# A change to a kernel

A Trainium2 kernel in Tile. Each change is traced through the code before it is run; then its result is given, and at the end why.

## The inputs

From the reference program:

~~~python
D_MODEL = 1024
BATCH = 1
SEQ = 256
DEPTH = 1
CHUNK = 64
A_HEADS = 8
A_LATENT = 128
IDX_HEADS = 8
IDX_DIM = 64
TOPK_KEYS_MAX = 256
A_QBLOCK = 64
REL_BUCKETS = 32
REL_MAX_DIST = 128
SSM_D_INNER = 1024
SSM_HEADDIM = 64
SSM_HEADS = SSM_D_INNER // SSM_HEADDIM
SSM_GROUPS = 4
SSM_STATE = 128
SSM_CONV = 4
SSM_CONV_DIM = SSM_D_INNER + 2 * SSM_GROUPS * SSM_STATE
DT_MIN = 0.001
DT_MAX = 0.1
N_EXPERTS = 32
TOPK_EXPERTS = 4
D_FF_EXPERT = D_MODEL
SWIGLU_LIMIT = 7.0
SWIGLU_ALPHA = 1.702
MOE_BLOCK = 256
DEEPNORM_ALPHA = (2.0 * DEPTH) ** 0.25
DEEPNORM_BETA = (8.0 * DEPTH) ** -0.25
LN_EPS = 1e-5
IN_SPLITS = (A_HEADS * A_LATENT, A_LATENT, IDX_HEADS * IDX_DIM, IDX_DIM, IDX_HEADS,
             SSM_D_INNER, SSM_CONV_DIM, SSM_HEADS, D_MODEL, D_MODEL)
D_IN_PROJ = sum(IN_SPLITS)
kernel_name = "hybrid_dsa_ssd_moe_streaming_block"
~~~

The reference program's inputs, by name, type and shape:

~~~text
x: float32 [1, 256, 1024]
c: float32 [1, 1024]
w_mod: float32 [1, 1024, 6144]
b_mod: float32 [1, 6144]
w_in: float32 [1, 1024, 6872]
kv_norm_w: float32 [1, 128]
idx_k_norm_w: float32 [1, 64]
idx_k_norm_b: float32 [1, 64]
rel_bias: float32 [32, 8]
conv_w: float32 [1, 4, 2048]
conv_b: float32 [1, 2048]
dt_bias: float32 [1, 16]
a_log: float32 [1, 16]
d_skip: float32 [1, 16]
ssm_norm_w: float32 [1, 1024]
w_proj_a: float32 [1, 1024, 1024]
w_proj_b: float32 [1, 1024, 1024]
w_out: float32 [1, 1024, 1024]
ln1_g: float32 [1, 1024]
ln1_b: float32 [1, 1024]
w_router: float32 [1, 1024, 32]
b_router: float32 [1, 32]
w1: float32 [1, 32, 1024, 2048]
b1: float32 [1, 32, 2048]
w2: float32 [1, 32, 1024, 1024]
b2: float32 [1, 32, 1024]
ln2_g: float32 [1, 1024]
ln2_b: float32 [1, 1024]
~~~

## The kernel

This version passes the check below. Parts that the changes do not touch are left out, as marked.

~~~python
import math
from contextlib import ExitStack
import numpy as np
import concourse.bass as bass
import concourse.tile as tile
from concourse import mybir
from concourse._compat import with_exitstack
F32 = mybir.dt.float32
F32R = mybir.dt.float32r
BF = mybir.dt.bfloat16
I32 = mybir.dt.int32
AF = mybir.ActivationFunctionType
OP = mybir.AluOpType
AX = mybir.AxisListType
PSUM = bass.MemoryType.PSUM
P = 128
D = 1024
S = 256
KD = 8
NH = 8
NE = 32
EPS = 1e-5
SWIGLU_LIMIT = 7.0
SWIGLU_ALPHA = 1.702
ALPHA = 2.0 ** 0.25
BIG = 1e30
GONE = -3e38
C_Q, C_KV, C_IQ, C_IK, C_Z, C_XBC, C_DT, C_GA, C_GB = 0, 1024, 1152, 1664, 1736, 2760, 4808, 4824, 5848
UNIT = 2048
RING_A = 4
RING_B = 9
RING_C = 4
EARLY = 4
F1 = F2 = F3 = F5 = 1
F4 = 2
F6 = 0
F7 = 1
F8 = 1
F9 = ()
DQ = 2
UG = (1, 3, 5)
SPL = 0
HW = {1: 2, 2: 2, 3: 2, 4: 6}
WARM = [0, 4, 16, 8, 1]
NA = 512
NB = 768
MARK = 0
MSB = (1, 3, 5, 6, 7)
MSZ = (0, 1, 2)
MSF = (1, 2, 3, 4, 5)
MSG = (0, 1, 2)
W512 = 5
T = 32
M = 64
FULL = 160
LATE = 2
def shape_constants():
    p = np.arange(P)
    f32 = np.float32
    ident = np.eye(P, dtype=f32)
# ... lines 61 to 67 stand in the diff
    adm = np.zeros((P, S), f32)
    adm[:64, 192:] = -BIG
    cst = np.concatenate([ident, trs, iota, fold, tri, tgt, adm, mask3], axis=1).astype(f32)
    rel = np.arange(384) - 255
    half, max_exact = 16, 8
    n = np.abs(rel)
    large = np.full(n.shape, max_exact, np.int64)
    for b in range(1, 9):
        large = np.where(n.astype(np.float64) ** 2 >= 64.0 * 2.0 ** b, max_exact + b, large)
    large = np.minimum(large, half - 1)
    bucket = (rel > 0) * half + np.where(n < max_exact, n, large)
    oh = (np.arange(32)[:, None] == bucket[None, :]).astype(f32)
    return {"cst": np.ascontiguousarray(cst), "t5": np.ascontiguousarray(oh)}
@with_exitstack
def kernel_body(ctx, tc, A, out, dbg=None):
    nc = tc.nc
    mm = nc.tensor.matmul
    tr = nc.tensor.transpose
    act = nc.scalar.activation
    V = nc.vector
    G = nc.gpsimd
    def dump(name, ap):
        if dbg is not None and (dbg is True or name in dbg):
            t = nc.dram_tensor("dbg_" + name, ap.shape, ap.dtype, kind="ExternalOutput").ap()
            nc.sync.dma_start(t, ap)
    def flat(ap):
        return ap.rearrange("p a b -> p (a b)")
    const = ctx.enter_context(tc.tile_pool(name="const", bufs=1))
    ring_a = ctx.enter_context(tc.tile_pool(name="ring_a", bufs=1))
    ring_b = ctx.enter_context(tc.tile_pool(name="ring_b", bufs=1))
    dram = ctx.enter_context(tc.tile_pool(name="dram", bufs=1, space=bass.MemoryType.DRAM))
    mstack = ExitStack()
    mgp = mstack.enter_context(tc.tile_pool(name="mgp", bufs=1, side="right"))
    fstack = ExitStack()
    fp = fstack.enter_context(tc.tile_pool(name="front", bufs=1))
    ps = fstack.enter_context(tc.tile_pool(name="fps", bufs=1, space=PSUM))
    def ring_tile():
        return ring_a.tile([P, UNIT], F32, name="wa", bufs=RING_A)
    last_ins, last_slab = [None], []
    def load_rows(src, tile_fn=ring_tile):
        r, n = src.shape[0] // P, src.shape[1]
        v = tile_fn()[:, :r * n].rearrange("p (a n) -> p a n", n=n)
        last_ins[0] = nc.sync.dma_start(v, src.rearrange("(a p) n -> p a n", p=P)).ins.name
        return v
    def bcast_rows(src, parts):
        n = src.shape[-1]
        return src.rearrange("(o n) -> o n", o=1).to_broadcast([parts, n])
# ... lines 115 to 128 stand in the diff
    b1s = const.tile([96, 2048], BF, name="b1s")
    mod_d = dram.tile([3, 4, 512], F32, name="mod_d")
    epst = const.tile([P, 1], F32, name="epst")
    V.memset(epst, EPS)
    identb = const.tile([P, P], BF, name="identb")
    V.tensor_copy(identb, ident)
    zb = const.tile([P, P], BF, name="zb")
    G.memset(zb, 0.0)
    onesb = const.tile([P, P], BF, name="onesb")
    G.memset(onesb, 1.0)
    def cut(k):
        return slice(k * P, (k + 1) * P)
    def ln_stats(pool, src, n):
        nch = (n + 511) // 512
        st = pool.tile([P, nch, 6], F32, name="ln_st", bufs=2)
        for i in range(nch):
            V.bn_stats(out=st[:, i, :], in_=src[:, i * 512:min(n, (i + 1) * 512)])
        mv = pool.tile([P, 4], F32, name="ln_mv", bufs=4)
        V.bn_aggr(out=mv[:, 0:2], in_=st)
        act(mv[:, 2:3], mv[:, 1:2], AF.Sqrt, bias=epst)
        V.reciprocal(out=mv[:, 3:4], in_=mv[:, 2:3])
        return mv[:, 0:1], mv[:, 3:4]
    def b8f(nm, dt=F32):
        return ring_b.tile([P, UNIT], dt, name=nm, tag="wb", bufs=RING_B)
    def b8(nm, dt=F32):
        return b8f(nm, dt).rearrange("p (k s) -> p k s", k=KD)
    def w512(nm):
        return fp.tile([P, 512], F32, name=nm, tag="w512", bufs=W512)
    def w256(nm):
        return fp.tile([P, S], F32, name=nm, tag="w256", bufs=4)
    def pj():
        return ps.tile([P, 512], F32, name="pj", bufs=3)
    def pm():
        return ps.tile([P, 512], F32, name="pm", bufs=3)
    def ptr():
        return ps.tile([P, 512], F32, name="ptr", bufs=2)
    ones = fp.tile([P, P], F32, name="ones")
    G.memset(ones, 1.0)
    crow = w512("crow")[0:8, 0:P]
    nc.scalar.dma_start(crow, A["c"].rearrange("o (a b) -> (o a) b", b=P))
    prmT = fp.tile([P, 104], F32, name="prmT")
    cT = fp.tile([P, KD], F32, name="cT")
# ... lines 171 to 184 left out
    def mod_step_v(part, k):
# ... lines 186 to 194 left out
        if k == KD - 1:
# ... lines 196 to 199 left out
    def mod_step(part, k, w=None):
# ... lines 201 to 203 left out
        for j in range(4):
            mm(mps[part][32 * j:32 * j + 32, :], lhsT=cT[:, k:k + 1].to_broadcast([P, 32]),
               rhs=w[:, 0, j * 512:(j + 1) * 512], start=(k == 0), stop=(k == KD - 1), skip_group_check=True)
    def mod_done(part):
        mrow = bms.pop()
        V.tensor_tensor(mrow, mps[part], mrow, op=OP.add)
# ... lines 210 to 231 left out
    def mod_half_step(o, q, w, dq=0):
        for a in range(2):
            k = 2 * q + a
            for i in range(2):
                j = 2 * a + i
                mm(o[32 * j:32 * j + 32, :], lhsT=cT[:, k:k + 1].to_broadcast([P, 32]), rhs=w[:, a, i, :],
                   start=(q == (0 if a == 0 else dq)), stop=(q == 3), skip_group_check=True)
    def mod_half_done(h, o, bm):
        V.tensor_tensor(bm, o, bm, op=OP.add)
# ... lines 241 to 250 left out
    def warm(o, n, prev=None):
        for _ in range(n):
            i = mm(o, lhsT=zb, rhs=identb[:, None, :].to_broadcast([P, 4, P]), start=True, stop=True, skip_group_check=True)
# ... lines 254 to 261 left out
    def w_parts():
        return [mgp.tile([P, KD * P], F32R, name=nm, bufs=3) for nm in ("wh", "wl")]
# ... lines 264 to 268 left out
    def half_prod(t, h, parts, ns=(0, 1, 2)):
        wh, wl = parts
        for n, (w, u) in enumerate(((wh, uTh), (wh, uTl), (wl, uTh))):
            if n not in ns:
                continue
            for i in range(4):
                k = 4 * h + i
                for a in range(2):
                    mm(t[:, a * S:(a + 1) * S], lhsT=w[:, i, a * P:(a + 1) * P], rhs=u[:, k, :],
                       start=False, stop=(k == KD - 1 and n == 2), skip_group_check=True)
    xt = [pj(), pj(), pj(), pm()]
    for t in xt:
        mm(t, lhsT=zb, rhs=identb[:, None, :].to_broadcast([P, 4, P]), start=True, stop=False, skip_group_check=True)
    mwa = []
    for q in range(4):
        mwa.append(mod_half_load(0, q))
        if q < 2:
            nc.sync.dma_start(x_t[:, q, :], A["x"][0, q * P:(q + 1) * P, :])
    bmh = [mod_half_bias(0)]
    small = nc.sync.dma_start
# ... lines 289 to 299 left out
    x_load(0, 2)
    mwb = [mod_half_load(1, q) for q in range(2)]
    xn = b8f("xn").rearrange("p (a b) -> p a b", a=2)
    xnT = b8("xnT")
    for tt in range(2):
        mu, rs = ln_stats(fp, x_t[:, tt, :], D)
        V.tensor_scalar(xn[:, tt, :], x_t[:, tt, :], mu, rs, op0=OP.subtract, op1=OP.mult)
    def x_turn(kps):
        for kp in kps:
            t = ptr()
            for a in range(2):
                for tt in range(2):
                    k = 2 * kp + a
                    j = tr(t[:, a * S + tt * P:a * S + (tt + 1) * P], xn[:, tt, k * P:(k + 1) * P], ident)
            v = flat(xnT[:, 2 * kp:2 * kp + 2, :])
            if kp % 2:
                V.tensor_copy(v, t)
            else:
                act(v, t, AF.Copy)
        return j
    x_turn(range(2))
    wh0, wl0 = (v.rearrange("p (k m) -> p k m", k=4) for v in w_parts())
    act(wh0, xw[0, 0], AF.Copy)
    mod_half_done(0, mph, bmh[0])
    wik = b8f("wik")[:, 0:KD * 112].rearrange("p (k n) -> p k n", k=KD)
    G.memset(wik[:, :, 72:96], 0.0)
    dtb = fp.tile([P, 2], F32, name="dtb")
    relb = fp.tile([32, NH], F32, name="relb")
    t5 = b8f("t5")[0:32, 0:384]
    cst2 = fp.tile([P, 512], F32, name="cst2")
    cst3 = b8f("cst3")[:, 0:384]
    kvw = fp.tile([P, P], F32, name="kvw")
    ikw = fp.tile([P, 2, 64], F32, name="ikw")
    dskip = fp.tile([P, 8], F32, name="dskip")
    dsr = A["d_skip"][0].rearrange("(o b t) -> t o b", o=1, t=2)
    def small_a():
        small(wik[:, :, 0:72], w_in[:, C_IK:C_IK + 72].rearrange("(k p) n -> p k n", p=P))
        small(wik[:, :, 96:112], w_in[:, C_DT:C_DT + 16].rearrange("(k p) n -> p k n", p=P))
        small(dtb[96:112, 0:1], A["dt_bias"][0].rearrange("(a o) -> a o", o=1))
        small(dtb[96:112, 1:2], A["a_log"][0].rearrange("(a o) -> a o", o=1))
# ... lines 340 to 348 stand in the diff
        for hf in range(2):
            small(dskip[64 * hf:64 * hf + 64, :], dsr[hf].to_broadcast([64, 8]))
    tri = cst2[:, 0:128]
    tgt = cst2[:, 128:256]
    adm = cst2[:, 256:512]
    mask3 = cst3
    def split_w(src, m=P):
        wh, wl = (v[:, 0:KD * m].rearrange("p (k m) -> p k m", k=KD) for v in w_parts())
        spl_n[0] += 1
        split(src, wh, wl, G if spl_n[0] % 2 == 0 else V)
        return wh, wl
    def prod(o, src, xh, xl, m=P, parts=None):
        wh, wl = parts or split_w(src, m)
        for k in range(KD):
            for i, (a, b) in enumerate(((wh, xh), (wh, xl), (wl, xh))):
                mm(o, lhsT=a[:, k, :], rhs=b[:, k, :], start=(k == 0 and i == 0), stop=(k == KD - 1 and i == 2),
                   skip_group_check=True)
    def slab(c0, n=256):
        return load_rows(w_in[:, c0:c0 + n])
    def pair(w, mid=None):
        t = pj()
        for a in range(2):
            prod(t[:, a * S:(a + 1) * S], w[:, :, a * P:(a + 1) * P], uTh, uTl)
            if mid and a == 0:
                mid()
        return t
    uTh, uTl = b8("uTh", F32R), b8("uTl", F32R)
    parts0 = wh0, wl0
    def modulate_u(h, parts=None, prev=None):
        for k in range(4 * h, 4 * h + 4):
            sc, sh = modT[:, 8 + k:9 + k], modT[:, k:k + 1]
            if k in (2, 5):
                V.tensor_scalar(uTh[:, k, :], xnT[:, k, :], sc, sh, op0=OP.mult, op1=OP.add)
            else:
                i = act(uTh[:, k, :], xnT[:, k, :], AF.Identity, bias=sh, scale=sc)
                if prev:
                    after(i, prev.ins.name)
                    prev = None
            u = w256("u")
            V.tensor_scalar(u, xnT[:, k, :], sc, sh, op0=OP.mult, op1=OP.add)
# ... lines 389 to 423 left out
    small(prm[0:64, :], A["conv_w"][0].rearrange("t (a b) -> (t a) b", b=P))
    small(prm[64:80, :], A["conv_b"][0].rearrange("(a b) -> a b", b=P))
    small(prm[80:88, :], A["ssm_norm_w"][0].rearrange("(a b) -> a b", b=P))
# ... lines 427 to 432 left out
    V.tensor_scalar(flat(x_t), flat(x_t), ALPHA, None, op0=OP.mult)
# ... lines 434 to 436 left out
    xs = b8("xs")
    bc = b8("bc")
    def conv_block(b, t):
        o = (xs if b < 8 else bc)[:, b % 8, :]
# ... lines 441 to 455 left out
    def rel_bias():
        rps = pm()
        relw = fp.tile([32, P], F32, name="relw")
        V.tensor_copy(relw.rearrange("p (h i) -> p h i", h=NH), relb.unsqueeze(2).to_broadcast([32, NH, 16]))
# ... lines 460 to 463 left out
        nc.scalar.dma_start(r_d[:, :, 0:384], rsb.unsqueeze(1).to_broadcast([P, 8, 384]))
# ... lines 465 to 475 left out
    act(flat(xs), flat(xs), AF.Silu)
# ... lines 477 to 497 left out
    V.reciprocal(out=dtmp[:, 2, :], in_=dtmp[:, 2, :])
# ... lines 499 to 511 left out
    for tt in range(2):
# ... lines 513 to 526 left out
    for tt in range(2):
# ... lines 528 to 532 left out
    for i, tt in enumerate((0, 1, 1)):
# ... lines 534 to 543 left out
    dump("xs", xs)
    dump("bc", bc)
    xdt = b8f("xdt").rearrange("p (a b) -> p a b", a=2)
    for tt in range(2):
        for hf in range(2):
            t = ptr()
            for i in range(4):
                tr(t[:, i * P:(i + 1) * P], xs[:, hf * 4 + i, tt * P:(tt + 1) * P], ident)
            V.tensor_tensor(xdt[:, tt, hf * 512:(hf + 1) * 512].rearrange("p (h d) -> p h d", d=64),
                            t.rearrange("p (h d) -> p h d", d=64),
                            dtT[:, tt, hf * 8:(hf + 1) * 8].unsqueeze(2).to_broadcast([P, 8, 64]), op=OP.mult)
# ... lines 555 to 576 left out
    def b1_split():
        f = w512("b1f")
        nc.sync.dma_start(f, A["b1"][0].rearrange("e (q c) -> (e q) c", c=512))
# ... lines 580 to 588 left out
    def kv_chain(tt):
# ... lines 590 to 596 left out
        V.reciprocal(out=st[:, 3:4], in_=st[:, 2:3])
# ... lines 598 to 604 left out
        V.tensor_scalar(wq[:, tt, :], t[:, 64:72], float(np.float32(8.0 ** -0.5)), 0.125, op0=OP.mult, op1=OP.mult)
# ... lines 606 to 608 left out
        V.tensor_tensor(ikx[:, 1:3, :], ikx[:, 0:1, :].to_broadcast([P, 2, 64]), ikw[:, 1:2, :].to_broadcast([P, 2, 64]),
# ... lines 610 to 623 left out
        (V if pr in F9 else G).tensor_tensor(yv, yv, zt, op=OP.mult)
    cbs, lms = {}, {}
    def ssd_a(b):
# ... lines 627 to 634 left out
        for hh in range(2):
# ... lines 636 to 638 left out
            mm(r[:, 0:384], lhsT=sel3[:, h:h + 1].to_broadcast([96, P]), rhs=c3, start=False, stop=True,
               skip_group_check=True)
            lm = fp.tile([P, 384], F32, name="lm", bufs=3)
            for i, bias in enumerate((ncs[:, 0, h:h + 1], suf[:, h:h + 1], ncs[:, 1, h:h + 1])):
# ... lines 643 to 645 left out
    def ssd_b(b):
# ... lines 647 to 654 left out
        V.scalar_tensor_tensor(yT[:, b, :], xs[:, b, :], dskip[:, b:b + 1], yps[:, 0:S], op0=OP.mult, op1=OP.add)
    msteps = [(part, k) for part in (1, 2) for k in range(KD)]
    mdone = []
    def m_step():
        if mdone:
            mod_done(mdone.pop())
        if msteps:
# ... lines 662 to 665 left out
            if k == KD - 1:
# ... lines 667 to 753 left out
        V.reciprocal(out=rst, in_=rst)
        obr[0] = rst
    def ob_out(p):
        t = pm()
        for i in range(2):
            g = 2 * p + i
            mm(t[:, i * S:(i + 1) * S], lhsT=ident[:, 32 * g:32 * g + 1].to_broadcast([P, P]), rhs=obr[0],
# ... lines 761 to 766 left out
    def p_gate(cg, pr, mid=None):
        t = pair(slab(cg + pr * 256), mid)
        sg = w512("sg")
        act(sg, t, AF.Sigmoid)
        sgs[cg, pr] = sg
    mob = b8("mob")
    mgTh = mgp.tile([P, UNIT], F32R, name="mgTh", tag="mgT1").rearrange("p (k s) -> p k s", k=KD)
    mgTl = mgp.tile([P, UNIT], F32R, name="mgTl", tag="mgT2").rearrange("p (k s) -> p k s", k=KD)
    def p_merge(cg, pr):
        wp, xh, xl = ("w_proj_b", obTh, obTl) if cg == C_GB else ("w_proj_a", oaTh, oaTl)
        w = load_rows(A[wp][0][:, pr * 256:(pr + 1) * 256])
# ... lines 778 to 782 left out
        sg = sgs[cg, pr]
        mo = flat(mob[:, 2 * pr:2 * pr + 2, :])
        if cg == C_GB:
            V.tensor_tensor(mo, sg, t, op=OP.mult)
        else:
            V.tensor_tensor(sg, sg, t, op=OP.mult)
            V.tensor_tensor(mo, mo, sg, op=OP.add)
            split(mo, flat(mgTh[:, 2 * pr:2 * pr + 2, :]), flat(mgTl[:, 2 * pr:2 * pr + 2, :]))
    PTs, lgs = {}, {}
    def att_a(tt, hg):
# ... lines 793 to 803 left out
        V.tensor_tensor(lgv, lgv, scos[tt][:, None, :].to_broadcast([P, per, nk]), op=OP.add)
        sm = fp.tile([P, 3, 4], F32, name="sm", bufs=2)
        V.tensor_reduce(out=sm[:, 0, 0:per], in_=lgv, axis=AX.X, op=OP.max, negate=True)
        for i in range(per):
            act(lgv[:, i, :], lgv[:, i, :], AF.Exp, bias=sm[:, 0, i:i + 1], accum_out=sm[:, 1, i:i + 1])
        V.reciprocal(out=sm[:, 2, 0:per], in_=sm[:, 1, 0:per])
        V.tensor_tensor(lgv, lgv, sm[:, 2, 0:per].unsqueeze(2).to_broadcast([P, per, nk]), op=OP.mult)
# ... lines 811 to 814 left out
        if tt not in PTs:
# ... lines 816 to 877 left out
    w1, w2 = A["w1"][0], A["w2"][0]
    wt = {}
    nl = [0]
    def load_b2():
        wt["b2"] = ring2()[0:32, 0:D]
        nc.sync.dma_start(wt["b2"], A["b2"][0])
    def load_fin():
        wt["fin"] = ring2()[0:3, 0:D]
        for r, v in enumerate((mod_rows(2, 2)[0:1, :], A["ln2_g"], A["ln2_b"])):
            nc.sync.dma_start(wt["fin"][r:r + 1, :], v)
    def load_unit(i, blk):
        e, j = divmod(i, 12)
        if j < KD:
# ... lines 891 to 895 left out
        elif e < NE - 1:
            q = j - KD
            wt[i] = load_rows(w2[e, q * 256:(q + 1) * 256, :], ring2)
        else:
            nh, kg = divmod(j - KD, 2)
            wt[i] = load_rows(w2[e, kg * 512:(kg + 1) * 512, nh * 512:(nh + 1) * 512], ring2)
    loads = [lambda blk, i=i: load_unit(i, blk) for i in range(12 * NE)]
    loads.insert(12 * (NE - 1), lambda blk: load_fin())
    loads.insert(12 * (NE - 2), lambda blk: load_b2())
    def load_more(n, blk=None):
        for _ in range(n):
            if loads:
                loads.pop(0)(blk)
# ... lines 909 to 911 left out
    wrt = rwt[:, 0:S].rearrange("p (k e) -> p k e", k=KD)
    wrm = lnp.tile([P, KD, NE], F32, name="wrm")
    nc.scalar.dma_start(wrt, A["w_router"][0].rearrange("(k p) e -> p k e", p=P))
    ws = rwt[:, 256:384].rearrange("p (j e) -> p j e", j=4)
    wsb = lnp.tile([P, 4, NE], F32, name="wsb")
    wv4 = rwt[:, 384:416].rearrange("p (j k) -> p j k", j=4)
    sc2 = const.tile([P, KD], F32, name="sc2")
    sh2 = modT[:, 24:32]
    brb = rwt[:, 416:448]
    nc.scalar.dma_start(brb, bcast_rows(A["b_router"][0], P))
    gbr = w256("gbr")[0:16, 0:P]
    for i, nm in enumerate(("ln1_g", "ln1_b")):
        nc.scalar.dma_start(gbr[8 * i:8 * i + 8, :], A[nm][0].rearrange("(k c) -> k c", c=P))
    gbT = prmT[:, 88:104].rearrange("p (g k) -> p g k", g=2)
    def router_weights():
# ... lines 927 to 929 left out
        V.tensor_scalar(sc2, modT[:, 32:40], 1.0, None, op0=OP.add)
        V.tensor_copy(wv4[:, 0, :], sh2)
        V.tensor_copy(wv4[:, 1, :], sc2)
        V.tensor_tensor(wv4[:, 2, :], sc2, gbT[:, 1, :], op=OP.mult)
        V.tensor_tensor(wv4[:, 3, :], sc2, gbT[:, 0, :], op=OP.mult)
        for j in range(4):
            V.tensor_tensor(wrm, wrt, wv4[:, j, :].unsqueeze(2).to_broadcast([P, KD, NE]), op=OP.mult)
            V.tensor_reduce(out=ws[:, j, :], in_=wrm.rearrange("p k e -> p e k"), axis=AX.X, op=OP.add)
        t = pm()
        mm(t[:, 0:4 * NE], lhsT=ones, rhs=flat(ws), start=True, stop=True)
        V.tensor_copy(flat(wsb), t[:, 0:4 * NE])
# ... lines 941 to 959 left out
    def mod_rows(part, j0):
        return mod_d[part, j0:j0 + 2, :].rearrange("(o a) b -> o (a b)", o=1).to_broadcast([P, D])
# ... lines 962 to 964 left out
    nc.scalar.dma_start(l1g, bcast_rows(A["ln1_g"][0], P))
    lo = b8f("lo")
    l1b = lo[:, 0:D]
    nc.scalar.dma_start(l1b, bcast_rows(A["ln1_b"][0], P))
    load_more(EARLY, last_slab[0])
# ... lines 970 to 972 left out
    ps = rstack.enter_context(tc.tile_pool(name="ops", bufs=1, space=PSUM, reuse_waits="tile"))
    l36 = const.tile([P, 2, 36], F32, name="l36")
    mskb = const.tile([P, 2, NE], BF, name="mskb")
    rm8 = const.tile([P, 2, 8], F32, name="rm8")
    for j in range(4):
        G.memset(l36[:, :, 32 + j:33 + j], -(2.0 ** (100 + j)))
    po = [[ps.tile([P, 512], F32, name="po%d%d" % (tt, hf)) for hf in range(2)] for tt in range(2)]
# ... lines 980 to 982 left out
    def out_mm(tt, hf, k, wh, wl, cs=slice(0, 512)):
        ts = slice(tt * P, (tt + 1) * P)
        for i, (x, w) in enumerate(((mgTh, wh), (mgTl, wh), (mgTh, wl))):
            j = mm(po[tt][hf][:, cs], lhsT=x[:, k, ts], rhs=w[:, cs], start=(k == 0 and i == 0),
                   stop=(k == KD - 1 and i == 2), skip_group_check=True)
        return j
    def out_add(tt, hf, eng, cs=slice(0, 512)):
        o = slice(hf * 512 + cs.start, hf * 512 + cs.stop)
        r1 = x_t[:, tt, o]
        tmp = lo[:, D + o.start:D + o.stop]
        V.tensor_tensor(tmp, po[tt][hf][:, cs], g1b[:, o], op=OP.mult)
# ... lines 994 to 996 left out
    xT2 = b8f("x1T").rearrange("p (t k s) -> p t k s", t=2, k=KD)
    lgt = lnp.tile([P, 2, 2, NE], F32, name="lgt")
# ... lines 999 to 1008 left out
    def sa(*a, **k):
        return seq("A", act(*a, **k))
    def spe(f, *a, **k):
        return seq("T", f(*a, **k))
    def dummies(n):
        for _ in range(n):
            spe(mm, pw, lhsT=zb, rhs=identb[:, None, :].to_broadcast([P, 4, P]), start=True, stop=True, skip_group_check=True)
# ... lines 1016 to 1023 left out
    def route_mm(tt, ks):
        for k in ks:
            spe(mm, prt[tt][:, 0:NE], lhsT=xT2[:, tt, k, :], rhs=wrm[:, k, :], start=(k == 0),
                stop=(k == KD - 1), skip_group_check=True)
    def aggr(mv, st):
        sv(V.bn_aggr, out=mv[:, 0:2], in_=st)
        sa(mv[:, 2:3], mv[:, 1:2], AF.Sqrt, bias=epst)
    def stats_rs(mv, nb=True):
        sv(V.reciprocal, out=mv[:, 3:4], in_=mv[:, 2:3])
# ... lines 1033 to 1045 left out
        sv(V.bn_stats, out=stb[tt][:, i, :], in_=x_t[:, tt, i * 512:(i + 1) * 512])
    def logit_a(tt):
        sv(V.scalar_tensor_tensor, lgt[:, tt, 0, :], wsb[:, 3, :], mv1[tt][:, 4:5], wsb[:, 2, :], op0=OP.mult, op1=OP.add)
    def logit_b(tt):
        sv(V.scalar_tensor_tensor, lgt[:, tt, 0, :], prt[tt][:, 0:NE], mv1[tt][:, 3:4], lgt[:, tt, 0, :],
# ... lines 1051 to 1060 left out
    def top4():
        l, m8 = [l36[:, tt, 0:NE] for tt in range(2)], [rm8[:, tt, :] for tt in range(2)]
        rk = [lnp.tile([P, 36], F32, name="rk", bufs=2) for _ in range(2)]
        for tt in range(2):
            sv(V.scalar_tensor_tensor, l[tt], lgt[:, tt, 1, :], mv2[tt][:, 3:4], wsb[:, 0, :], op0=OP.mult, op1=OP.add)
        for tt in range(2):
            sv(V.max, out=m8[tt], in_=l[tt])
        for tt in range(2):
            sv(V.tensor_copy, m8[tt][:, 4:8], l36[:, tt, 32:36])
        for tt in range(2):
            sv(V.match_replace, out=rk[tt], in_to_replace=m8[tt], in_values=l36[:, tt, :], imm_value=GONE)
        for tt in range(2):
            sv(V.tensor_scalar, mskb[:, tt, :], rk[tt][:, 0:NE], -2e38, None, op0=OP.is_lt)
    for hf in range(2):
        wos = []
        for kk in range(2):
            w = load_rows(A["w_out"][0][kk * 512:(kk + 1) * 512, hf * 512:(hf + 1) * 512])
            for a in range(2):
                q = 2 * kk + a
                if hf and q == 3:
# ... lines 1081 to 1085 left out
                split(w[:, a * 2:a * 2 + 2, :], wh, wl, G if hf and a else V)
                wos.append((wh, wl))
                if hf == 0:
                    for i in range(2):
                        for tt in range(2):
                            out_mm(tt, hf, 2 * q + i, wh[:, i, :], wl[:, i, :])
        if hf == 0:
# ... lines 1093 to 1100 left out
    def last_mm(tt, cs):
        for k in range(KD):
            wh, wl = wos[k // 2]
            j = out_mm(tt, 1, k, wh[:, k % 2, :], wl[:, k % 2, :], cs)
        order["T"] = j.ins.name
# ... lines 1106 to 1153 left out
    top4()
    dump("x1", x_t)
    dump("n2", n2)
    rstack.close()
    mstack.close()
    mp = ctx.enter_context(tc.tile_pool(name="moe", bufs=1, side="right", reuse_waits="tile"))
    ps = ctx.enter_context(tc.tile_pool(name="mps", bufs=1, space=PSUM, reuse_waits="tile"))
    load_more(NR - EARLY)
    acc = [[ps.tile([P, 512], F32, name="acc%d%d" % (tt, hf)) for hf in range(2)] for tt in range(2)]
    X = [ps.tile([P, 512], F32, name="px%d" % i) for i in range(2)]
    Y = [ps.tile([P, 512], F32, name="py%d" % i) for i in range(2)]
    gates = mp.tile([P, 2, NE], F32, name="gates")
    posm = mp.tile([P, 2, NE], F32, name="posm")
    gp = mp.tile([P, 2, NE, 3], BF, name="gp")
    cnt = mp.tile([P, NE + 1], I32, name="cnt")
    trsb = mp.tile([P, P], BF, name="trsb")
    G.tensor_copy(trsb, trs)
    selc = mp.tile([96, NE], BF, name="selc")
    for j in range(3):
        G.tensor_copy(selc[32 * j:32 * j + 32, :], ident[0:32, 0:32])
    t = X[0]
    spe(mm, t[:, 0:32], lhsT=trsb, rhs=mskb[:, 0, :], start=True, stop=True, skip_group_check=True)
    spe(mm, t[:, 32:64], lhsT=trsb, rhs=mskb[:, 1, :], start=True, stop=False, skip_group_check=True)
    spe(mm, t[:, 32:64], lhsT=onesb, rhs=mskb[:, 0, :], start=False, stop=True, skip_group_check=True)
    spe(mm, t[:, 64:96], lhsT=onesb, rhs=mskb[:, 0, :], start=True, stop=False, skip_group_check=True)
    spe(mm, t[:, 64:96], lhsT=onesb, rhs=mskb[:, 1, :], start=False, stop=True, skip_group_check=True)
    for tt in range(2):
        for nh in range(2):
            spe(mm, acc[tt][nh], lhsT=zb, rhs=identb[:, None, :].to_broadcast([P, 4, P]), start=True, stop=False,
                skip_group_check=True)
    pw = Y[1]
    dummies(WARM[4])
    sv(V.scalar_tensor_tensor, flat(posm), t[:, 0:64], 1.0, flat(mskb), op0=OP.add, op1=OP.mult)
    most = mp.tile([P, 1], F32, name="most")
    sv(V.tensor_reduce, out=most, in_=t[:, 64:96], axis=AX.X, op=OP.max)
    sv(V.scalar_tensor_tensor, most, t[:, 64:65], float(FULL - M), most, op0=OP.add, op1=OP.max)
    sv(V.tensor_copy, cnt[:, 0:NE], t[:, 64:96])
    sv(V.tensor_copy, cnt[:, NE:NE + 1], most)
    dump("posm", posm)
    dump("cnt", cnt)
# ... lines 1194 to 1205 stand in the diff
    def onehot(oh, e, io, base):
        for tt in range(2):
            if base:
                V.tensor_scalar(oh[:, tt, :], io, float(base), posm[:, tt, e:e + 1], op0=OP.add, op1=OP.is_equal)
# ... lines 1210 to 1223 stand in the diff
        sT, gs = buf("sT" + nm, [2, P], F32R, bufs), buf("gs" + nm, [1], F32, bufs)
        tb = t.bitcast(BF)
        for tt in range(2):
            tr(tb[:, tt * P:(tt + 1) * P], oh[:, tt, :], identb)
        for tt in range(2):
            mm(t[:, 256:259], lhsT=oh[:, tt, :], rhs=gp[:, tt, e, :], start=(tt == 0), stop=(tt == 1),
               skip_group_check=True)
# ... lines 1231 to 1243 stand in the diff
    def first_bias(e, h, m):
        for c in range(4):
            t, j = h[c * m // P], c * m % P
            mm(t[j:j + m, :], lhsT=selc[:, e:e + 1].to_broadcast([96, m]), rhs=b1v[:, :, c * 256:c * 256 + 256],
               start=True, stop=False, skip_group_check=True)
    def first_mm(w, x, h, m, k):
        for c in range(4):
            t, j = h[c * m // P], c * m % P
            mm(t[j:j + m, :], lhsT=x[:, k, 0:m], rhs=w[:, :, c * 256:c * 256 + 256], start=False,
               stop=(k == KD - 1), skip_group_check=True)
    def turn(us, h, a):
        for i, u in enumerate(us):
            for c in range(2):
                tr(h[i][:, cut(c)], u[:, cut(c)], ident)
            act(a[:, i * 256:i * 256 + 256], h[i][:, 0:256], AF.Copy)
    def second_mm(w, y, a, m, k):
        n = P // m
        j = k % n
        c, q = k % 2, k // 2
        b = q // n * 256 + c * P + q % n * m
        mm(y[m * j:m * j + m, :], lhsT=a[:, b:b + m], rhs=w, start=(k < n), stop=(k >= KD - n), skip_group_check=True)
    def w2_part(e, k, nh):
        if e < NE - 1:
            return wt[e * 12 + KD + k // 2][:, k % 2, nh * 512:(nh + 1) * 512]
        return wt[e * 12 + KD + nh * 2 + k // 4][:, k % 4, :]
    def scale_y(y, gs, tag=None):
        v = [wide(nm, F32R) if tag else buf(nm, [512], F32R, 2) for nm in ("yh", "yl")]
        act(v[0], y, AF.Copy, scale=gs)
        V.scalar_tensor_tensor(v[1], y, gs, v[0].bitcast(F32), op0=OP.mult, op1=OP.subtract)
        return v
    def scatter(nh, sT, v):
        for tt in range(2):
            for y in v:
                mm(acc[tt][nh], lhsT=sT[:, tt, :], rhs=y, start=False, stop=False, skip_group_check=True)
    counts, hints = {}, {}
    def load_count(e):
# ... lines 1280 to 1327 stand in the diff
        with tc.If(counts[e] > LOW[p], label="%s%d_%d" % (nm, e, p)):
            if p < 3:
                will(e, nm, p + 1)
            f(e, p, *a)
# ... lines 1332 to 1344 stand in the diff
            nc.sync.dma_start(v, w2[e, q * 256:(q + 1) * 256, :].rearrange("(a p) n -> p a n", p=P))
            for k in range(2 * q, 2 * q + 2):
                for nh in range(2):
                    second_mm(v[:, k % 2, nh * 512:(nh + 1) * 512], y[nh], a, M, k)
        for nh in range(2):
            scatter(nh, sg[0], scale_y(y[nh], sg[1], "t2k"))
    def gate_values():
        for tt in range(2):
# ... lines 1353 to 1366 stand in the diff
        V.tensor_tensor(gr, gr, gp[:, :, :, 1], op=OP.subtract)
        V.tensor_copy(gp[:, :, :, 2], gr)
    st2 = buf("st2", [2, 2, 6])
    def res(tt, hf, eng):
        cs = slice(hf * 512, (hf + 1) * 512)
        tmp = wide("ftmp")
        V.tensor_tensor(tmp, acc[tt][hf], fin[0][:, cs], op=OP.mult)
        eng.tensor_tensor(x_t[:, tt, cs], x_t[:, tt, cs], tmp, op=OP.add)
    def res_stats(tt, hf):
        V.bn_stats(out=st2[:, tt, hf, :], in_=x_t[:, tt, hf * 512:(hf + 1) * 512])
    fin = {}
    def fin_split():
        r, o = wt["fin"], ring2()
        fin[0], fin[1] = o[:, 0:D], o[:, D:2 * D]
        o = ring2()
        fin[2] = o[:, 0:D]
        h = o[:, D:2 * D].bitcast(BF)[0:96, 0:D]
        V.memset(h, 0.0)
        for j in range(3):
            V.tensor_copy(h[32 * j:32 * j + 3, :], r)
            if j < 2:
                V.tensor_tensor(r, r, h[32 * j:32 * j + 3, :], op=OP.subtract)
        fin[3] = h
    def fin_row(i, hf, t):
        cs = slice(hf * 512, (hf + 1) * 512)
        mm(t, lhsT=selc[:, i:i + 1].to_broadcast([96, P]), rhs=fin[3][:, cs], start=True, stop=True,
           skip_group_check=True)
        if hf:
            V.tensor_copy(fin[i][:, cs], t)
        else:
            act(fin[i][:, cs], t, AF.Copy)
    FC = 768, 864
    fmv = [buf("fmv", [6], bufs=2) for _ in range(2)]
    def fin_mv(tt):
        mv = fmv[tt]
        V.bn_aggr(out=mv[:, 0:2], in_=st2[:, tt])
        act(mv[:, 2:3], mv[:, 1:2], AF.Sqrt, bias=epst)
    def fin_a(tt):
        a = x_t[:, tt, 0:FC[tt]]
        V.scalar_tensor_tensor(a, a, fmv[tt][:, 0:1], fin[1][:, 0:FC[tt]], op0=OP.subtract, op1=OP.mult)
    def fin_nb(tt):
        mv = fmv[tt]
        V.reciprocal(out=mv[:, 3:4], in_=mv[:, 2:3])
        V.scalar_tensor_tensor(mv[:, 4:5], mv[:, 0:1], -1.0, mv[:, 3:4], op0=OP.mult, op1=OP.mult)
    def fin_b(tt):
        mv, fc = fmv[tt], FC[tt]
        a, b = x_t[:, tt, 0:fc], x_t[:, tt, fc:]
        act(b, b, AF.Identity, bias=mv[:, 4:5], scale=mv[:, 3:4])
        G.tensor_tensor(b, b, fin[1][:, fc:], op=OP.mult)
        G.tensor_tensor(b, b, fin[2][:, fc:], op=OP.add)
        V.scalar_tensor_tensor(a, a, mv[:, 3:4], fin[2][:, 0:fc], op0=OP.mult, op1=OP.add)
        o = out[0, tt * P:(tt + 1) * P, :]
        (nc.scalar if tt else nc.sync).dma_start(o[:, 0:fc], a)
        nc.sync.dma_start(o[:, fc:], b)
    order_all = ctx.enter_context(tc.manual_schedule())
    xg, hg = {}, {}
    def pair_hots(q):
        hg[q] = buf("hg", [2, 2, M], bufs=2)
        xg[q] = buf("xg", [KD, 2 * M], bufs=2)
        for i in range(2):
            onehot(hg[q][:, :, i, :], 2 * q + i, iota64[:, 0:M], 0)
    def pair_gather(q, half):
        gather(hg[q].rearrange("p t e s -> p t (e s)"), xg[q], 4 * half, Y[0], 2 * M)
    def xs(e):
        o = e % 2 * M
        return xg[e // 2][:, :, o:o + M]
    pair_hots(0)
    pair_gather(0, 0)
    pair_gather(0, 1)
# ... lines 1436 to 1452 stand in the diff
        for k in range(KD):
# ... lines 1454 to 1488 stand in the diff
            dw = ring2()
            worst = nc.values_load(cnt[0:1, NE:NE + 1], min_val=0, max_val=512)
            with tc.If(worst > FULL):
                for i in range(NE):
                    n = nc.values_load(cnt[0:1, i:i + 1], min_val=0, max_val=256)
                    for base in range(FULL if i else M, 256, M):
                        with tc.If(n > base):
                            rest(i, base, dw)
        if e == NE - 3:
            gTs = wide("gTs")[0:32, :]
            b2s = wt["b2"]
            for tt in range(2):
                t = (X[0], Y[0])[tt]
                tr(t[0:32, 0:P], gates[:, tt, :], ident)
                V.tensor_copy(gTs[:, tt * P:(tt + 1) * P], t[0:32, 0:P])
            for tt in range(2):
                for nh in range(2):
                    mm(acc[tt][nh], lhsT=gTs[:, tt * P:(tt + 1) * P], rhs=b2s[:, nh * 512:(nh + 1) * 512], start=False,
                       stop=False, skip_group_check=True)
            load_more(1)
        if e == NE - 2:
# ... lines 1510 to 1525 stand in the diff
    fin_mv(0)
    fin_a(0)
    fin_nb(0)
    res_stats(1, 1)
    fin_mv(1)
    fin_b(0)
    fin_a(1)
    fin_nb(1)
    fin_b(1)
_INS = ['x', 'c', 'w_mod', 'b_mod', 'w_in', 'kv_norm_w', 'idx_k_norm_w', 'idx_k_norm_b', 'rel_bias', 'conv_w', 'conv_b',
        'dt_bias', 'a_log', 'd_skip', 'ssm_norm_w', 'w_proj_a', 'w_proj_b', 'w_out', 'ln1_g', 'ln1_b', 'w_router',
        'b_router', 'w1', 'b1', 'w2', 'b2', 'ln2_g', 'ln2_b']
def build(nc, inputs, dbg=None):
    arrays = {}
    aps = {}
    items = [(n, np.ascontiguousarray(np.asarray(inputs[n]))) for n in _INS] + list(shape_constants().items())
    for name, a in items:
        arrays["in_" + name] = a
        aps[name] = nc.dram_tensor("in_" + name, a.shape, mybir.dt.from_np(a.dtype), kind="ExternalInput").ap()
    out = nc.dram_tensor("out", (1, S, D), F32, kind="ExternalOutput").ap()
    with tile.TileContext(nc) as tc:
        kernel_body(tc, aps, out, dbg)
    return arrays
def kernel(**inputs):
    import concourse.bacc as bacc
    from concourse.bass_utils import run_bass_kernel_spmd
    nc = bacc.Bacc("TRN2", target_bir_lowering=False, num_devices=1)
    arrays = build(nc, inputs)
    r = run_bass_kernel_spmd(nc, [arrays], core_ids=[0])
    return r.results[0]["out"]
~~~

## The check

Each version is built for the chip and then run in the instruction-level simulator with its race detector on. The run must end, and the outputs must be finite and agree with the reference within bounds. A version can fail by a data race, a semaphore race, a deadlock, NaN or inf, wrong values, a read of memory that it has not written, or a refusal by the build. The simulator fills memory that was never written with NaN and refuses most reads of bytes that still belong to an earlier tile. Tile gives a tile its slot at its first write; tiles of one tag take their slots in the order in which the code first writes them, while other ready work may be reordered; a deadlock over slots is found when the kernel is built.

## Change 1, to the kernel above

~~~diff
--- before.py
+++ after.py
@@ -61,7 +61,7 @@
     tri = (p[:, None] <= p[None, :]).astype(f32)
     tgt = (p[:, None] > p[None, :]).astype(f32)
     trs = (p[:, None] < p[None, :]).astype(f32)
-    iota = np.tile(np.concatenate([p % 32 + 1, p % 64 + 1, p + 1]).astype(f32)[None, :], (P, 1))
+    iota = np.tile(np.concatenate([p % 32 + 1, p % 64 + 1]).astype(f32)[None, :], (P, 1))
     fold = (p[:, None] % 32 == np.arange(32)[None, :]).astype(f32)
     causal = np.where(p[:, None] > p[None, :], f32(-2.0 ** 100), f32(0))
     mask3 = np.concatenate([causal, np.zeros((P, P), f32), causal], axis=1)
@@ -115,14 +115,13 @@
     w_mod = A["w_mod"][0]
     w_in = A["w_in"][0]
     b_mod = A["b_mod"][0]
-    cst = const.tile([P, 672], F32, name="cst")
+    cst = const.tile([P, 544], F32, name="cst")
     nc.scalar.dma_start(cst[:, 0:128], A["cst"][:, 0:128])
     ident = cst[:, 0:128]
     trs = cst[:, 128:256]
     iota32 = cst[:, 256:384]
     iota64 = cst[:, 384:512]
-    iota128 = cst[:, 512:640]
-    fold = cst[:, 640:672]
+    fold = cst[:, 512:544]
     x_t = const.tile([P, 2, D], F32, name="x_t")
     n2 = const.tile([P, 2, D], F32, name="n2")
     modT = const.tile([P, 48], F32, name="modT")
@@ -340,9 +339,9 @@
         small(relb, A["rel_bias"])
         small(t5, A["t5"])
     def small_b():
-        small(cst2, A["cst"][:, 672:1184])
-        small(cst3, A["cst"][:, 1184:1568])
-        small(cst[:, 128:672], A["cst"][:, 128:672])
+        small(cst2, A["cst"][:, 544:1056])
+        small(cst3, A["cst"][:, 1056:1440])
+        small(cst[:, 128:544], A["cst"][:, 128:544])
         small(kvw, bcast_rows(A["kv_norm_w"][0], P))
         small(ikw[:, 0, :], bcast_rows(A["idx_k_norm_w"][0], P))
         small(ikw[:, 1, :], bcast_rows(A["idx_k_norm_b"][0], P))
@@ -1194,12 +1193,10 @@
     def buf(nm, shape, dt=F32, bufs=1, tag=None):
         return mp.tile([P] + shape, dt, name=nm, tag=tag or nm, bufs=bufs)
     def wide(nm, dt=F32):
-        return buf(nm, [512], dt, 4, "t2k")
-    def act_tiles(spare):
-        return (wide("go"), wide("so")) if spare else (buf("gu", [512]), buf("sgm", [256]))
+        return buf(nm, [512], dt, 3, "t2k")
     aT = buf("aT", [256])
     aTs = {1: buf("aT1", [256]), 2: buf("aT2", [512]), 3: buf("aT3", [256])}
-    xo = buf("xo", [KD, M])
+    xo, xp = buf("xo", [KD, M]), buf("xp", [KD, T])
     b1v = b1s.rearrange("p (g c) -> p g c", g=2)
     LOW = {1: T, 2: M, 3: 2 * M}
     WIDE = {1: T, 2: M, 3: T}
@@ -1210,14 +1207,14 @@
             else:
                 V.tensor_scalar(oh[:, tt, :], io, posm[:, tt, e:e + 1], None, op0=OP.is_equal)
     def gather(oh, x, k0, t, m):
-        n = 512 // m
+        n = min(512 // m, KD)
         for i in range(n):
             for tt in range(2):
                 mm(t[:, i * m:(i + 1) * m], lhsT=n2[:, tt, cut(k0 + i)], rhs=oh[:, tt, :], start=(tt == 0),
                    stop=(tt == 1), skip_group_check=True)
         ks = slice(k0, k0 + n)
         o = x[:, ks, :]
-        V.tensor_tensor(o, t.rearrange("p (a s) -> p a s", a=n), sc2[:, ks].unsqueeze(2).to_broadcast([P, n, m]),
+        V.tensor_tensor(o, t[:, 0:n * m].rearrange("p (a s) -> p a s", a=n), sc2[:, ks].unsqueeze(2).to_broadcast([P, n, m]),
                         op=OP.mult)
         G.tensor_tensor(o, o, sh2[:, ks].unsqueeze(2).to_broadcast([P, n, m]), op=OP.add)
     def slots(e, oh, t, nm, bufs):
@@ -1231,13 +1228,11 @@
         V.tensor_copy(flat(sT), tb[:, 0:256])
         V.tensor_reduce(out=gs, in_=t[:, 256:259], axis=AX.X, op=OP.add)
         return sT, gs
-    def swiglu(h, spare=False):
-        (gu, sg), w = act_tiles(spare), 256
-        gt, ut = gu[:, 0:w], gu[:, w:2 * w]
-        V.tensor_scalar(gt, h[:, 0:w], SWIGLU_LIMIT, None, op0=OP.min)
-        sg = sg[:, 0:w]
+    def swiglu(h, nm="u"):
+        gt, sg, ut = buf("gt", [256]), buf("sgm", [256]), buf(nm, [256])
+        V.tensor_scalar(gt, h[:, 0:256], SWIGLU_LIMIT, None, op0=OP.min)
         act(sg, gt, AF.Sigmoid, scale=SWIGLU_ALPHA)
-        V.tensor_scalar(ut, h[:, w:2 * w], -SWIGLU_LIMIT, SWIGLU_LIMIT, op0=OP.max, op1=OP.min)
+        V.tensor_scalar(ut, h[:, 256:512], -SWIGLU_LIMIT, SWIGLU_LIMIT, op0=OP.max, op1=OP.min)
         V.scalar_tensor_tensor(ut, ut, 1.0, gt, op0=OP.add, op1=OP.mult)
         V.tensor_tensor(ut, ut, sg, op=OP.mult)
         return ut
@@ -1280,48 +1275,47 @@
         counts[e] = nc.values_load(cnt[0:1, e:e + 1], min_val=0, max_val=256)
         for p in (1, 2, 3):
             hints[e, p] = counts[e] > LOW[p]
-    more, hots = {}, {}
+    more, hots, us = {}, {}, {}
     def put_hot(e, io, base, nm, bufs=1):
         o = buf("hp" + nm, [2, P], BF, bufs)
         onehot(o, e, io, base)
         return o
-    def own_gather(e, g):
-        gather(g, xo, 0, X[1], M)
-    def more_hots(e, base, io, early=False):
-        g = buf("hgo" if early else "hgx", [2, M])
-        onehot(g, e, iota64[:, 0:M], base)
-        return g, put_hot(e, io, base, "o" if early else "x")
-    def more_in(e, hot, nm):
-        g, put = hot
-        own_gather(e, g)
-        return slots(e, put, Y[1], nm, 1)
+    def gather_hot(nm, e, base, m=M):
+        g = buf(nm, [2, m])
+        onehot(g, e, iota64[:, 0:m], base)
+        return g
     def more_first(e, p):
         if p == 1:
             with tc.If(counts[e] > M):
-                more[e, 2] = more_in(e, hots[e, 2], "2")
-            x, h, m = xs(e)[:, :, T:M], (Y[0],), T
+                gather(hots[e], xo, 0, X[0], M)
+            x, h = xs(e)[:, :, T:M], (Y[0],)
+        elif p == 2:
+            with tc.If(counts[e] > LOW[3]):
+                gather(gather_hot("hgx", e, LOW[3], T), xp, 0, X[0], T)
+            x, h = xo, (X[1], Y[1])
         else:
-            if p == 3:
-                more[e, 3] = more_in(e, more_hots(e, LOW[3], iota32), "3")
-            m = WIDE[p]
-            x, h = xo, (X[1], Y[1])[0:m // T]
+            x, h = xp, (Y[0],)
+        m = WIDE[p]
         first_bias(e, h, m)
         for k in range(KD):
             first_mm(wt[e * 12 + k], x, h, m, k)
-        us = [swiglu(t, True) for t in h]
-        if p == 1:
-            more[e, 1] = slots(e, hots[e, 1], Y[1], "1", 1)
-        turn(us, h, aTs[p])
+        us[e, p] = [swiglu(t, "u%d%d" % (p, i)) for i, t in enumerate(h)]
     def more_second(e, p, nhs):
         m = WIDE[p]
+        if nhs[0] == 0:
+            t = (X[1],) if p == 1 else (X[1], Y[1]) if p == 2 else (Y[0],)
+            turn(us[e, p], t, aTs[p])
+            more[e, p] = slots(e, put_hot(e, iota64 if p == 2 else iota32, LOW[p], "o"), X[0] if p == 3 else Y[1],
+                               str(p), 1)
         ys = (X[1], Y[1]) if p == 2 else (X[0], Y[0])
-        v = {}
+        v = None
         for nh in nhs:
             for k in range(KD):
                 second_mm(w2_part(e, k, nh), ys[nh], aTs[p], m, k)
-            v[nh] = scale_y(ys[nh], more[e, p][1], "t2k")
-        for nh in nhs:
-            scatter(nh, more[e, p][0], v[nh])
+            if v:
+                scatter(*v)
+            v = nh, more[e, p][0], scale_y(ys[nh], more[e, p][1], "t2k")
+        scatter(*v)
     def will(e, nm, p=1):
         tc.mark_branch_hint_location("%s%d_%d" % (nm, e, p), hint=hints[e, p], engines=[mybir.EngineType.PE])
     def if_more(e, nm, f, *a, p=1):
@@ -1332,13 +1326,14 @@
             if p < 3:
                 if_more(e, nm, f, *a, p=p + 1)
     def rest(e, base, dw):
-        sg = more_in(e, more_hots(e, base, iota64), "2")
+        gather(gather_hot("hgo", e, base), xo, 0, X[1], M)
+        sg = slots(e, put_hot(e, iota64, base, "o"), Y[1], "2", 1)
         h, a = (X[0], Y[0]), aTs[2]
         first_bias(e, h, M)
         for k in range(KD):
             nc.sync.dma_start(dw, w1[e, cut(k), :])
             first_mm(dw.rearrange("p (g c) -> p g c", g=2), xo, h, M, k)
-        turn([swiglu(t, True) for t in h], h, a)
+        turn([swiglu(t, "u2%d" % i) for i, t in enumerate(h)], h, a)
         y = X[1], Y[1]
         for q in range(4):
             v = dw.rearrange("p (a n) -> p a n", n=D)
@@ -1353,14 +1348,14 @@
             m8 = rm8[:, tt, :]
             nm = buf("rnm", [4], bufs=2)
             V.tensor_scalar(nm[:, 0:1], m8[:, 0:1], -1.0, None, op0=OP.mult)
-            ex = buf("rex", [NE], bufs=2)
+            ex = xo[:, 2, tt * NE:(tt + 1) * NE]
             act(ex, l36[:, tt, 0:NE], AF.Exp, bias=nm[:, 0:1])
             V.tensor_tensor(ex, ex, mskb[:, tt, :], op=OP.mult)
             V.tensor_reduce(out=nm[:, 1:2], in_=ex, axis=AX.X, op=OP.add)
             V.reciprocal(out=nm[:, 2:3], in_=nm[:, 1:2])
             V.tensor_scalar(gates[:, tt, :], ex, nm[:, 2:3], None, op0=OP.mult)
         dump("gates", gates)
-        gr = buf("gr", [2, NE])
+        gr = xo[:, 0:2, 0:NE]
         V.tensor_copy(gp[:, :, :, 0], gates)
         V.tensor_tensor(gr, gates, gp[:, :, :, 0], op=OP.subtract)
         V.tensor_copy(gp[:, :, :, 1], gr)
@@ -1436,17 +1431,14 @@
     late = []
     for e in range(NE):
         last = e == NE - 1
-        if e:
-            load_count(e)
         q = e // 2 + 1
         if q < NE // 2 and e % 2 == 0:
             pair_hots(q)
         put = put_hot(e, iota32 if e else iota64, 0, "", 2)
         h, y, m, a = (X[0],), (X[1], Y[1]), T, aT
         if e:
-            hots[e, 1] = put_hot(e, iota32, T, "f")
-            hots[e, 2] = more_hots(e, M, iota64, True)
-            will(e, "a")
+            if_more(e, "a", more_first)
+            will(e, "b0_" if last else "b")
         else:
             h, m, a = (X[0], Y[0]), M, aTs[2]
         first_bias(e, h, m)
@@ -1454,35 +1446,30 @@
             first_mm(wt[e * 12 + k], xs(e), h, m, k)
             if k == 1 and e == 0:
                 gate_values()
-            if e == 0:
-                load_more(1)
-            if k == 1 and last:
-                for v in late:
-                    scatter(*v)
-                for i in range(3):
-                    for hf in range(2):
-                        fin_row(i, hf, (X[1], Y[1])[hf])
-        us = [swiglu(t, i > 0) for i, t in enumerate(h)]
-        if e:
-            if_more(e, "a", more_first)
-            load_more(KD)
+            load_more(1)
+        ub = [swiglu(t, "u2%d" % i if i else "u") for i, t in enumerate(h)]
+        for v in late:
+            scatter(*v)
+        if last:
+            for i in range(3):
+                for hf in range(2):
+                    fin_row(i, hf, (X[1], Y[1])[hf])
+        elif q < NE // 2:
+            pair_gather(q, e % 2)
+        sT, gs = slots(e, put, Y[1], "", 2)
+        turn(ub, h, a)
         if not last:
             if e:
-                will(e, "b")
-            for v in late:
-                scatter(*v)
-            if q < NE // 2:
-                pair_gather(q, e % 2)
-        sT, gs = slots(e, put, Y[1], "", 2)
-        turn(us, h, a)
-        if not last:
+                if_more(e, "b", more_second, (0, 1))
+            load_count(e + 1)
+            hots[e + 1] = gather_hot("hgo", e + 1, M)
+            will(e + 1, "a")
             for k in range(KD):
                 for nh in range(2):
                     second_mm(w2_part(e, k, nh), y[nh], a, m, k)
+                if k % 2 and not (e == LATE and k == KD - 1):
+                    load_more(1)
             late = [(nh, sT, scale_y(y[nh], gs)) for nh in range(2)]
-            if e:
-                if_more(e, "b", more_second, (0, 1))
-            load_more(3 if e == LATE else 4)
         if e == 0:
             V.tensor_scalar(flat(x_t), flat(x_t), ALPHA, None, op0=OP.mult)
         if e == LATE:
@@ -1510,16 +1497,17 @@
             fin_split()
     e = NE - 1
     for nh in range(2):
+        if nh:
+            will(e, "b1_")
+        if_more(e, "b%d_" % nh, more_second, (nh,))
         for k in range(KD):
             second_mm(w2_part(e, k, nh), y[nh], aT, T, k)
-        will(e, "b%d_" % nh)
-        v = scale_y(y[nh], gs)
-        if_more(e, "b%d_" % nh, more_second, (nh,))
-        scatter(nh, sT, v)
+        scatter(nh, sT, scale_y(y[nh], gs))
         if nh == 0:
             for tt in range(2):
                 res(tt, 0, G)
-                res_stats(tt, 0)
+            res_stats(0, 0)
+    res_stats(1, 0)
     res(0, 1, V)
     res_stats(0, 1)
     res(1, 1, G)
~~~

### Trace

1. The hunks in order.
- Constants: `iota` drops its `p + 1` block; `cst` goes from 672 to 544 columns, and `fold`, `cst2` and `cst3` offsets move.
- `wide` (tag `t2k`) goes from 4 buffers to 3. `act_tiles` goes. `xp` [KD, T] is added beside `xo`.
- `gather` caps `n` at KD. `swiglu` uses tiles `gt`, `sgm` and a named result tile.
- `more_hots`, `more_in` and `own_gather` become `gather_hot`. `more_first` and `more_second` are rearranged, with `us[e, p]` carried between two Ifs.
- `rest` takes its one-hot from tag `hgo`, and `put_hot` from tag `hpo`.
- `gate_values` borrows `xo` for `ex` and `gr`.
- The expert loop runs the extra blocks before the main block, makes `hots[e + 1]` (tag `hgo`) one expert ahead and moves the weight loads. The last expert's second products are reordered.

2. Constants. The widths are ident 128, trs 128, iota 256, fold 32, in all 544. `iota32` at 256:384 and `iota64` at 384:512 are the two kept blocks, and `fold` at 512:544 matches. Then tri and tgt (256) plus adm (256) end at 1056, and mask3 (384) ends at 1440. The three `small_b` slices agree. Line 43's `iota128` has no remaining printed use.

3. `gather`. With m = 128, n = min(4, 8) = 4, as before. With m = 64, n = 8 and the columns are 512. With m = 32, n would be 16 and is now 8, over `t[:, 0:256]`. So `xp` [8, 32] is filled completely, and `xo` [8, 64] too. One bank is used each time, and each column group's two matmuls finish before the next group's start. The operands suit VectorE (one PSUM input) and GpSimd (SBUF only).

4. Slot coverage. `LOW` is 32, 64, 128 and `WIDE` is 32, 64, 32, so the blocks cover 0–32, 32–64, 64–128 and 128–160, with FULL = 160. `hots[e]` has base M = 64 with `iota64`, giving positions 65 to 128; `hgx` has base 128 with 32 columns. `put_hot` uses iota64 for p = 2 and iota32 otherwise. These agree.

5. PSUM in `more_first`. p = 1 gathers into X[0] and computes in Y[0]. p = 2 gathers into X[0] and computes in X[1], Y[1]. p = 3 computes in Y[0] after `swiglu` has read it. The main block then starts X[0]. Are X[1], Y[1] still holding the previous expert's result when p = 2 begins? `late = [(nh, sT, scale_y(y[nh], gs)) ...]` had already moved that into SBUF tiles `yh`, `yl`, two buffers each; only the scatter is deferred. Closed.

6. PSUM in `more_second`. p = 1 transposes into X[1] and puts slots in Y[1], with outputs X[0], Y[0]. p = 2 transposes into both X[1], Y[1], copies out, then slots in Y[1]. p = 3 transposes in Y[0] with slots in X[0], and outputs follow. The main activation has already been copied to `aT` by `turn(ub, h, a)`. Nothing live is overwritten.

7. `t2k` with 3 buffers. For nh = 0, `scale_y` takes two. For nh = 1, the products come first, then `scatter(*v)`, then the next `scale_y`; the tuple is built after that scatter. So at most two are needed plus a freed one. On the last expert, `b0_` scatters nh = 0 before leaving its If, so the same holds; `more[e, p]` and `aTs[p]` persist to `b1_`, with one buffer per tag and no later writer of that tag in between.

8. `us[e, p]`. Tags `u10`, `u20`, `u21`, `u30` are written in the "a" If and read by `turn` in the "b" If with the same counts. In `rest` the tags `u20`, `u21` are written and read within one call, after expert 2's "b" If and before expert 3's "a" If. No tile there outlives its successor.

9. Tag `hgo`, which has `bufs=1` by `buf`'s default. Its writers in program order: at e = 0, `hots[e + 1] = gather_hot("hgo", e + 1, M)` writes hots[1]; at e = 1 hots[1] is read in `gather(hots[e], xo, 0, X[0], M)`, and later hots[2] is written; at e = 2 hots[2] is read, and later hots[3] is written. That alternation needs only one slot.

10. `rest` is called under `if e == LATE:` with LATE = 2; the last context line of that hunk is `if e == LATE:`, and `dw = ring2()` follows it. This stands after the `if not last:` block of e = 2, so hots[3] already occupies the slot. Then `gather(gather_hot("hgo", e, base), xo, 0, X[1], M)` asks for a new `hgo` tile. Is hots[3] finished? Its reader is in `more_first(3, 1)`, traced at e = 3, after `rest`.

11. A release depends on all accessors of a tile, so hots[3]'s slot is freed only after the gather at e = 3. The first write of `rest`'s `hgo` tile needs that slot and comes earlier. Could the e = 3 gather be moved ahead? It lies in an If scheduled as a unit, under `tc.manual_schedule()`, and it follows `rest` in order on X[0] and `xo` too. So the first write in `rest` waits on a reader placed behind it. The previous text had `rest` use `hgx`, distinct from the early `hgo`, so this cycle is new. It does not depend on the counts, since the Ifs are laid out at build time.

12. Other places. `put_hot(..., "o")` in `rest` and in `more_second` is consumed by `slots` at once. `ex = xo[:, 2, ...]` and `gr` use 64 and 32 of 64 columns, at e = 0 before any gather into `xo`. Weight loads: the extra block of expert e now reads `wt[e * 12 + k]` before the main block, so each `load_more(1)` follows that unit's last reader; the second phase loads after odd k, again after both readers. At LATE one load is withheld for `dw`.

13. Weighing. Indices, PSUM use and the other tags close. The `hgo` slot cycle at expert 2 is certain on every schedule and is met while building. The alternative reading, that the slot is handed over and e = 3 reads another tile's bytes, is less fitting, since the slot is held until its last accessor. The forecast is a deadlock over the `hgo` slot, reported by the build.

Verdict before the run: it deadlocks (chance of passing: 5 in 100).

### Result

The version deadlocked.

~~~text
DeadlockException: Deadlock detected!
Tile hgo_4897 (needed by I-4881, BassTileConditionalBlock from kernel.py::1478) is waiting for a slot of tag 'hgo' (without tag= or offset=, a tile's tag is its name) of pool 'moe' (bufs=1); all of that tag's slots are held by hgo_4830.
If the tiles on a line above must be live at the same time, raise bufs= for their tag or give some of them another tag.
  line 1541, in kernel: arrays = build(nc, inputs)
  line 1534, in build: with tile.TileContext(nc) as tc:
~~~

## Why change 1 failed

Another version passed the same check. Against the failing version:

~~~diff
--- before.py
+++ after.py
@@ -1281,7 +1281,7 @@
         onehot(o, e, io, base)
         return o
     def gather_hot(nm, e, base, m=M):
-        g = buf(nm, [2, m])
+        g = buf(nm, [2, M])[:, :, 0:m]
         onehot(g, e, iota64[:, 0:m], base)
         return g
     def more_first(e, p):
@@ -1326,7 +1326,7 @@
             if p < 3:
                 if_more(e, nm, f, *a, p=p + 1)
     def rest(e, base, dw):
-        gather(gather_hot("hgo", e, base), xo, 0, X[1], M)
+        gather(gather_hot("hgx", e, base), xo, 0, X[1], M)
         sg = slots(e, put_hot(e, iota64, base, "o"), Y[1], "2", 1)
         h, a = (X[0], Y[0]), aTs[2]
         first_bias(e, h, M)
~~~

The `moe` pool gives tag `hgo` one slot, because `buf` defaults to `bufs=1`. At expert 2 the loop runs `hots[e + 1] = gather_hot("hgo", e + 1, M)`, which makes `hots[3]`. Its only printed reader is `gather(hots[e], xo, 0, X[0], M)` in `more_first`, reached at e = 3.

Under `if e == LATE:` with `LATE = 2`, which comes before that reader, `rest` calls `gather(gather_hot("hgo", e, base), xo, 0, X[1], M)`. Its first write needs the held slot. The block waits for a reader queued behind it, and that reader's block comes after `rest`, with which it also shares `xo` and `X[0]`. The counts do not matter, since the body of each `If` is laid out at build time.

The message names `hgo_4897`, wanted by a conditional block, and `hgo_4830` as the holder. By the hunk headers, line 1478 of the changed file is `with tc.If(worst > FULL):`, three lines below `if e == LATE:`, so the waiting tile is one that `rest` asks for; the holder, numbered before that block, fits `hots[3]`, the only `hgo` tile made earlier whose reader is still to come. The code and the message both give the tag one slot (`bufs=1`); that Tile releases a tile only after all its accessors is the rule that keeps the slot held.

The repair's `gather_hot("hgx", e, base)` cures it, since `hgx` is otherwise used only for `p == 2` and consumed at once. `buf(nm, [2, M])[:, :, 0:m]` gives both `hgx` uses one width. The starting kernel's `rest` used `hgx` as well, through `more_hots` without `early`, apart from the early `hgo`.

On a chip. The build stops while the instructions are being ordered, so no program exists and nothing reaches a chip.

The trace in hindsight. Steps 9 to 11 decided it: one `hgo` slot, `hots[3]` already written when `rest` is laid out, and its reader only at e = 3. That is the cycle reported, found for the right cause.

Step 2 is false in "Line 43's `iota128`": the definition is `iota128 = cst[:, 512:640]`, in the hunk that starts at 115. Its claim that no use remains is borne out, since the other version builds and passes.

The `hgo` counts, the `LOW` and `WIDE` ranges and the 1440-column total recount correctly. Step 13's alternative, a read of another tile's bytes, is settled against by the message. The trace named no second fault. The pass of the other version agrees with its closures on `t2k`, the `u` tags and the PSUM banks.

To carry over. When a change makes a tile one iteration ahead under a one-slot tag, list every other writer of that tag between its creation and its last read, including rarely taken `If` blocks, which are laid out whatever the counts are.
